# Last PLE layer and final norm split into two token halves, with dense weights re-laid into per-column slabs on the host

A Trainium2 kernel in raw Bass for eight cores, reviewed for correctness before it was run.

## The reference

~~~python
import jax, jax.numpy as jnp
from jax import lax
import numpy as np
D_MODEL = 2048
BATCH = 4
SEQ = 2048
DEPTH = 2
DEC_BATCH = 128
DEC_SEQ = 1
PAST_LEN = 16384
PAGE_SIZE = 128
N_MIXERS = 2
CHUNK = 128
E_A = D_MODEL
H_A = 8
DH_A = E_A // H_A
E_B = D_MODEL
CONV_K = 3
D_FF = ((8 * D_MODEL // 3 + 255) // 256) * 256
D_PLE = 256
N_A = (DEPTH + 1) // 2
N_B = DEPTH // 2
EPS = 1e-6
kernel_name = "hybrid_gmlp_shortconv_macaron_decode_step"
def _rmsnorm(x, g):
    xf = x.astype(jnp.float32)
    y = xf * lax.rsqrt(jnp.mean(xf * xf, axis=-1, keepdims=True) + EPS)
    return (y * g.astype(jnp.float32)).astype(x.dtype)
def _layernorm(x, g, b):
    xf = x.astype(jnp.float32)
    mu = jnp.mean(xf, axis=-1, keepdims=True)
    var = jnp.mean(jnp.square(xf - mu), axis=-1, keepdims=True)
    y = (xf - mu) * lax.rsqrt(var + EPS)
    return (y * g.astype(jnp.float32) + b.astype(jnp.float32)).astype(x.dtype)
def _swiglu(x, w_gate, w_up, w_down):
    return (jax.nn.silu(x @ w_gate) * (x @ w_up)) @ w_down
def _chunk_gmlp_mixer(a, w_in, ln_g, ln_b, w_s, b_s, w_out):
    n, L, _ = a.shape
    c = min(L, CHUNK)
    z = jax.nn.gelu(a @ w_in)
    u, v = jnp.split(z, 2, axis=-1)
    v = _layernorm(v, ln_g, ln_b)
    mask = jnp.tril(jnp.ones((c, c), dtype=bool))
    w = w_s[:, :c, :c]
    w = jnp.where(mask[None], w, jnp.zeros_like(w)).astype(v.dtype)
    vg = v.reshape(n, L // c, c, H_A, DH_A)
    s = jnp.einsum('hts,nkshd->nkthd', w, vg) + b_s[:, :c].T.astype(v.dtype)[None, None, :, :, None]
    y = u * s.reshape(n, L, E_A)
    return y @ w_out, v
def _short_conv_mixer(a, conv_state, w_in, w_conv, w_out):
    L = a.shape[1]
    bg, cg, xh = jnp.split(a @ w_in, 3, axis=-1)
    ci = cg * xh
    xp = jnp.concatenate([conv_state.astype(ci.dtype), ci], axis=1)
    co = w_conv[0] * xp[:, 0:L]
    for k in range(1, CONV_K):
        co = co + w_conv[k] * xp[:, k:k + L]
    return (bg * co) @ w_out, xp[:, L:]
def _trunk(x, p, conv_state, W):
    h = x
    conv_new, v_new = [], []
    for i in range(DEPTH):
        h = h + 0.5 * _swiglu(_rmsnorm(h, W['ffn1_norm'][i]), W['ffn1_w_gate'][i], W['ffn1_w_up'][i], W['ffn1_w_down'][i])
        a = _rmsnorm(h, W['mix_norm'][i])
        j = i // N_MIXERS
        if i % N_MIXERS == 0:
            m, v = _chunk_gmlp_mixer(a, W['a_w_in'][j], W['a_ln_g'][j], W['a_ln_b'][j], W['a_w_s'][j], W['a_b_s'][j], W['a_w_out'][j])
            v_new.append(v)
        else:
            st = conv_state[j] if conv_state is not None else jnp.zeros((x.shape[0], CONV_K - 1, E_B), x.dtype)
            m, st_new = _short_conv_mixer(a, st, W['c_w_in'][j], W['c_w_conv'][j], W['c_w_out'][j])
            conv_new.append(st_new)
        h = h + m
        h = h + 0.5 * _swiglu(_rmsnorm(h, W['ffn2_norm'][i]), W['ffn2_w_gate'][i], W['ffn2_w_up'][i], W['ffn2_w_down'][i])
        gate = jax.nn.sigmoid(_rmsnorm(h, W['ple_norm'][i]) @ W['ple_w_gate'][i])
        h = h + gate * (p[i] @ W['ple_w_proj'][i])
    y = _rmsnorm(h, W['final_norm'])
    return y, jnp.stack(conv_new), jnp.stack(v_new)
def setup_inputs(seed: int = 0) -> dict:
    key = jax.random.key(seed)
    ks = iter(jax.random.split(key, 40))
    def nrm(shape, scale):
        return jax.random.normal(next(ks), shape, jnp.float32) * scale
    def gain(shape):
        return 1.0 + 0.05 * jax.random.normal(next(ks), shape, jnp.float32)
    return {
        "x_prompt": nrm((BATCH, SEQ, D_MODEL), 1.0),
        "x_sample": nrm((DEC_BATCH, DEC_SEQ, D_MODEL), 1.0),
        "state_conv": nrm((N_B, DEC_BATCH, CONV_K - 1, E_B), 1.0),
        "p_prompt": nrm((DEPTH, BATCH, SEQ, D_PLE), 1.0),
        "p_sample": nrm((DEPTH, DEC_BATCH, DEC_SEQ, D_PLE), 1.0),
        "ffn1_norm": gain((DEPTH, D_MODEL)),
        "ffn1_w_gate": nrm((DEPTH, D_MODEL, D_FF), D_MODEL ** -0.5),
        "ffn1_w_up": nrm((DEPTH, D_MODEL, D_FF), D_MODEL ** -0.5),
        "ffn1_w_down": nrm((DEPTH, D_FF, D_MODEL), D_FF ** -0.5),
        "mix_norm": gain((DEPTH, D_MODEL)),
        "a_w_in": nrm((N_A, D_MODEL, 2 * E_A), D_MODEL ** -0.5),
        "a_ln_g": gain((N_A, E_A)),
        "a_ln_b": nrm((N_A, E_A), 0.02),
        "a_w_s": nrm((N_A, H_A, CHUNK, CHUNK), CHUNK ** -0.5),
        "a_b_s": 1.0 + nrm((N_A, H_A, CHUNK), 0.1),
        "a_w_out": nrm((N_A, E_A, D_MODEL), E_A ** -0.5),
        "c_w_in": nrm((N_B, D_MODEL, 3 * E_B), D_MODEL ** -0.5),
        "c_w_conv": nrm((N_B, CONV_K, E_B), CONV_K ** -0.5),
        "c_w_out": nrm((N_B, E_B, D_MODEL), E_B ** -0.5),
        "ffn2_norm": gain((DEPTH, D_MODEL)),
        "ffn2_w_gate": nrm((DEPTH, D_MODEL, D_FF), D_MODEL ** -0.5),
        "ffn2_w_up": nrm((DEPTH, D_MODEL, D_FF), D_MODEL ** -0.5),
        "ffn2_w_down": nrm((DEPTH, D_FF, D_MODEL), D_FF ** -0.5),
        "ple_norm": gain((DEPTH, D_MODEL)),
        "ple_w_gate": nrm((DEPTH, D_MODEL, D_MODEL), D_MODEL ** -0.5),
        "ple_w_proj": nrm((DEPTH, D_PLE, D_MODEL), D_PLE ** -0.5),
        "final_norm": gain((D_MODEL,)),
    }
def reference(x_prompt, x_sample, state_conv, p_prompt, p_sample,
              ffn1_norm, ffn1_w_gate, ffn1_w_up, ffn1_w_down,
              mix_norm, a_w_in, a_ln_g, a_ln_b, a_w_s, a_b_s, a_w_out,
              c_w_in, c_w_conv, c_w_out,
              ffn2_norm, ffn2_w_gate, ffn2_w_up, ffn2_w_down,
              ple_norm, ple_w_gate, ple_w_proj, final_norm):
    W = {
        'ffn1_norm': ffn1_norm, 'ffn1_w_gate': ffn1_w_gate, 'ffn1_w_up': ffn1_w_up, 'ffn1_w_down': ffn1_w_down,
        'mix_norm': mix_norm, 'a_w_in': a_w_in, 'a_ln_g': a_ln_g, 'a_ln_b': a_ln_b,
        'a_w_s': a_w_s, 'a_b_s': a_b_s, 'a_w_out': a_w_out,
        'c_w_in': c_w_in, 'c_w_conv': c_w_conv, 'c_w_out': c_w_out,
        'ffn2_norm': ffn2_norm, 'ffn2_w_gate': ffn2_w_gate, 'ffn2_w_up': ffn2_w_up, 'ffn2_w_down': ffn2_w_down,
        'ple_norm': ple_norm, 'ple_w_gate': ple_w_gate, 'ple_w_proj': ple_w_proj, 'final_norm': final_norm,
    }
    y_prompt, new_conv_prompt, _ = _trunk(x_prompt, p_prompt, None, W)
    y_sample, new_conv_sample, new_chunk_v_sample = _trunk(x_sample, p_sample, state_conv, W)
    return (y_prompt, y_sample, new_conv_prompt, new_conv_sample, new_chunk_v_sample)
~~~

## The kernel before

This version passed the check below.

Parts that the change does not touch are left out, as marked.

~~~python
import contextlib
import numpy as np
import concourse.bass as bass
import concourse.mybir as mybir
from concourse.bass_utils import run_bass_kernel_spmd
F32 = mybir.dt.float32
BF16 = mybir.dt.bfloat16
F16 = mybir.dt.float16
AF = mybir.ActivationFunctionType
ALU = mybir.AluOpType
D = 2048
DFF = 5632
NCH = 16
NF = 44
DPLE = 256
NMAIN = 1024
NEXT = 2
NSAMP = 16
C_EXT = NMAIN
C_SAMP = NMAIN + NEXT
NTOK = C_SAMP + NSAMP
TH = 1044
NH = TH // 2
NS = NH // 2
TT = [(0, 348), (348, 348), (696, 348)]
GROUPS = [(0, 512), (512, 512), (1024, TH - 1024)]
PIECES = [(0, 8), (8, 16), (16, 24), (24, 34), (34, 44)]
KP = 8
MAXJ = 5
SMAX = 64.0
EPS = 1e-6
N_CORES = 8
SCRATCH = 4096
PAGE = 32
NPAGE = 229376 // PAGE
G_FFN1, G_MIX, G_FFN2, G_PLE = 0, 2, 4, 6
G_LNG, G_LNB, G_WC = 8, 9, 10
G_FIN = 13
G_W0 = 14
NGRP = 15
# ... lines 41 to 55 left out
class Sync:
# ... lines 57 to 69 left out
    def _sem(self, key, name):
        if key not in self.sems:
            self.sems[key] = self.es.enter_context(self.nc.semaphore(name))
# ... lines 73 to 76 left out
        return self.sems[key]
    def _learn(self, eng, k, v):
        kn = self.known[eng]
        if kn.get(k, 0) < v:
            kn[k] = v
        for k2, v2 in self.seen[k].get(v, {}).items():
            if kn.get(k2, 0) < v2:
                kn[k2] = v2
    def _waits(self, eng, rs, ws):
        deps = {}
        for k in self.sems:
            lw, rd = self.last_w[k], self.readers[k]
            v = 0
            for a, b in rs:
                v = max(v, int(lw[a:b].max()))
            for a, b in ws:
                v = max(v, int(lw[a:b].max()), int(rd[a:b].max()))
            if v:
                deps[k] = v
        self._wait_all(eng, deps)
    def _wait_all(self, eng, deps):
        kn = self.known[eng]
        for k, v in deps.items():
            if k == "pe" and eng == "pe":
                continue
            if kn.get(k, 0) >= v:
                continue
            self.engs[eng].wait_ge(self.sems[k], v)
            self._learn(eng, k, v)
    def _record(self, key, val, eng, rs, ws):
        self.seen[key][val] = dict(self.known[eng])
        for a, b in rs:
            self.readers[key][a:b] = val
        for a, b in ws:
            for k in self.sems:
                self.last_w[k][a:b] = 0
                self.readers[k][a:b] = 0
            self.last_w[key][a:b] = val
    @staticmethod
    def _spans(aps):
        return [s for ap in aps for s in span_of(ap)]
    def op(self, eng, reads, writes, emit):
        rs, ws = self._spans(reads), self._spans(writes)
        self._waits(eng, rs, ws)
        inst = emit()
        self.cnt[eng] += 1
        inst.then_inc(self.sems[eng], 1)
        self._record(eng, self.cnt[eng], eng, rs, ws)
    def dma(self, queue, reads, writes, semkey, emit):
        rs, ws = self._spans(reads), self._spans(writes)
        self._sem(semkey, "s_" + "_".join(str(k) for k in semkey))
        self._waits(queue, rs, ws)
        inst = emit()
        self.cnt[semkey] += 16
        inst.then_inc(self.sems[semkey], 16)
        self._record(semkey, self.cnt[semkey], queue, rs, ws)
        self.dma_events[semkey] = self.cnt[semkey]
    def finish(self):
        deps = {e: self.cnt[e] for e in ("pe", "act", "dve", "pool") if self.cnt[e] > 0}
        deps.update(self.dma_events)
        self._wait_all("sp", deps)
def build_program():
    nc = bass.Bass("TRN2", target_bir_lowering=False, dynamic_dma_scratch_size=SCRATCH)
    def din(name, shape):
        return nc.dram_tensor(name, list(shape), F32, kind="ExternalInput").ap()
    def dout(name, shape):
        return nc.dram_tensor(name, list(shape), F32, kind="ExternalOutput").ap()
    xin = din("xin", (NCH, 128, TH))
    pin = din("pin", (2, 128, 2 * TH))
    stc = din("stc", (NSAMP, 2, D))
    stin = din("stin", (128, 32 * NSAMP))
    cols = din("cols", (128, NGRP * 16))
    identd = din("ident", (128, 128))
    trid = din("tri", (128, 128))
    wd = {}
    for nm in ("ffn1", "ffn2"):
        for l in range(2):
            wd[nm, "g", l] = din("%s_g%d" % (nm, l), (NF // 2, 128, 4096))
            wd[nm, "u", l] = din("%s_u%d" % (nm, l), (NF // 2, 128, 4096))
            wd[nm, "d", l] = din("%s_d%d" % (nm, l), (DFF * D,))
    wd["a_in"] = din("a_w_in", (1, D, 2 * D))
    wd["a_out"] = din("a_w_out", (1, D, D))
    wd["c_in"] = din("c_w_in", (1, D, 3 * D))
    wd["c_out"] = din("c_w_out", (1, D, D))
    wd["ple_g"] = din("ple_w_gate", (2, D, D))
    wd["ple_p"] = din("ple_w_proj", (2, DPLE, D))
    wst_in = din("wst_in", (128, 8 * 128))
    a_b_s = din("a_b_s", (1, 8, 128))
    y_out = dout("y", (NCH, 128, TH))
    nc_out = dout("ncn", (128, NCH * 18))
    ncs_out = dout("ncs", (NSAMP, D))
    vs_out = dout("vs", (128, NCH * NSAMP))
    at = [(nc.sbuf_base + 31) // 32 * 32]
    def place(size):
        a = at[0]
        at[0] = a + (size + 31) // 32 * 32
        assert at[0] <= nc.sbuf_usable_end, at[0]
        return a
    names = {}
    def view(name, shape, dt, off):
        names[name] = names.get(name, 0) + 1
        return nc.alloc_sbuf_tensor_at("%s_v%d" % (name, names[name]), [128] + list(shape), dt, offset=off)
    def new(name, shape, dt):
        size = (2 if dt in (BF16, F16) else 4)
        for n in shape:
            size *= n
        return view(name, shape, dt, place(size))
    colt = new("colt", [NGRP * 16], F32)
    ident_b = new("ident_b", [128], BF16)
    ones_f = new("ones_f", [128], F32)
    ones_b = new("ones_b", [128], BF16)
    mean_f = new("mean_f", [128], F32)
    mean_b = new("mean_b", [128], BF16)
    mean_q = new("mean_q", [128], BF16)
    sq3 = new("sq3", [NCH, TH - 1024], BF16)
    h = new("h", [NCH, TH], F32)
    XB = 7 * KP * NH * 2
    HB = 7 * MAXJ * NH * 2
    XNB = NCH * TH * 2
    VB = (TH * 4 + 31) // 32 * 32
    HV = (NH * 4 + 31) // 32 * 32
    ARENA_SIZE = XB + XNB + VB
    AR = place(ARENA_SIZE)
    W0 = place(36864)
    RAW = {0: W0, 1: W0 + 20480, 2: W0 + 28672}
    NEW = {1: W0 + 8192, 0: W0 + 14336}
    SLOT = [W0, W0 + 4096, W0 + 8192]
    MI = place(0)
    MISC_SIZE = nc.sbuf_usable_end - MI
    rstdF = view("rstdF", [TH], F32, MI)
    sF = view("sF", [TH], F32, MI + VB)
    NT = 5
    tbuf = [view("tb", [NH], F32, MI + 2 * VB + i * HV) for i in range(NT)]
    b12 = view("b12", [NH], F16, MI + 2 * VB + NT * HV)
    sgr = view("sgr", [2, TH], F16, MI + VB)
    SQC = (MI + MISC_SIZE - VB) // 32 * 32
    s2 = view("s2", [TH], F32, SQC)
    assert 2 * VB + NT * HV + NH * 2 <= MISC_SIZE
    assert 2 * VB + NT * HV + HV <= MISC_SIZE, (MISC_SIZE, 2 * VB + NT * HV + HV, VB, HV)
    sqs_ffn = [view("sqt", [TH], BF16, MI + 2 * VB + (NT - 2 + i) * HV) for i in range(3)]
    sqs_std = [view("sqt", [TH], BF16, MI + 2 * VB + i * HV) for i in range(2)]
    sq_last = view("sqt", [TH], BF16, W0 + 20480)
    acc_ffn = view("acc", [TH], F32, MI + VB)
    acc_std = view("acc", [TH], F32, W0 + 20480)
    acc_ple = view("acc", [TH], F32, W0 + 28672)
    def x_ops(off):
        return view("xop", [7, KP, NH], F16, AR + off)
    def h_ops(off):
        return view("hop", [7, MAXJ, NH], F16, AR + off)
    plan = []
    def plan_std(name, l, k0, nk, c0):
        plan.append(("std", name, l, k0, nk, c0))
    def plan_ffn(nm, l):
        for f0, f1 in PIECES:
# ... lines 231 to 233 left out
            for d in range(NCH // 2):
                plan.append(("ffn", nm, "d", l, (f1 - f0) // 2, (f0, d)))
    def plan_ple(l):
        for d in range(NCH):
            plan_std("ple_g", l, 0, 16, d * 128)
            plan_std("ple_p", l, 0, 2, d * 128)
    plan_ffn("ffn1", 0)
    for c in range(NCH):
        plan_std("a_in", 0, 0, 16, D + c * 128)
    for c in range(NCH):
        plan_std("a_in", 0, 0, 16, c * 128)
    for d in range(NCH):
        plan_std("a_out", 0, 0, 16, d * 128)
    plan_ffn("ffn2", 0)
    plan_ple(0)
    plan_ffn("ffn1", 1)
    for c in range(NCH):
        plan_std("c_in", 0, 0, 16, D + c * 128)
        plan_std("c_in", 0, 0, 16, 2 * D + c * 128)
        plan_std("c_in", 0, 0, 16, c * 128)
    for d in range(NCH):
        plan_std("c_out", 0, 0, 16, d * 128)
    plan_ffn("ffn2", 1)
    plan_ple(1)
    with contextlib.ExitStack() as es:
        S = Sync(nc, es)
        E = es.enter_context
        ps = E(nc.psum_tensor("ps", [128, 8, 512], F32))
        psb = ps[:].bitcast(BF16)
        def bank(b, n=512, p=128):
            return ps[0:p, b, 0:n]
        PA, PB, S0, S1 = [0, 1, 2], [3, 4, 5], 6, 7
        def gcol(g, c):
            return colt[:, g * 16 + c:g * 16 + c + 1]
        def tt(eng, out, a, b, op):
            e = S.engs[eng]
            S.op(eng, [a, b], [out], lambda: e.tensor_tensor(out=out, in0=a, in1=b, op=op))
        def stt(eng, out, a, scalar, b, op0, op1, more=()):
            e = S.engs[eng]
            S.op(eng, [a, b, *more], [out], lambda: e.scalar_tensor_tensor(
                out=out, in0=a, scalar=scalar, in1=b, op0=op0, op1=op1))
        def tsc(eng, out, a, scalar, op, more=()):
            e = S.engs[eng]
            S.op(eng, [a, *more], [out], lambda: e.tensor_scalar(out=out, in0=a, scalar1=scalar, scalar2=None, op0=op))
        def act(out, a, func, more=(), **kw):
            S.op("act", [a, *more], [out], lambda: nc.scalar.activation(out=out, in_=a, func=func, **kw))
        def load(key, out, src, **kw):
            S.dma("sp", [], [out], key, lambda: nc.sync.dma_start(out=out, in_=src, **kw))
        def store(key, dst, a):
            S.dma("sp", [a], [], key, lambda: nc.sync.dma_start(out=dst, in_=a))
        load(("cst", 0), colt[:], cols)
        for t, v in ((ones_f, 1.0), (ones_b, 1.0), (mean_f, 1.0 / D), (mean_b, 1.0 / D), (mean_q, 4.0 / D)):
            S.op("dve", [], [t[:]], lambda t=t, v=v: nc.vector.memset(t[:], v))
        wst = {"issued": 0, "used": 0, "nstd": 0, "nffn": 0}
        place_of = {}
        owner = np.full(NPAGE, -1, np.int32)
        def own(ap, i):
            return all((owner[a:b] == i).all() for a, b in span_of(ap))
        def wissue(early=None):
            i = wst["issued"] if early is None else early
            ent = plan[i]
            if i in place_of:
                wst["issued"] += 1
                return
            if ent[0] == "std":
                _, name, l, k0, nk, c0 = ent
                if plan[i - 1][0] == "ffn":
                    wst["nstd"] = 0
                s = wst["nstd"] % 3
                wst["nstd"] += 1
                t = view("wsl", [16, 128], BF16, SLOT[s])
                src = wd[name][l].rearrange("(k p) c -> p k c", p=128)[:, k0:k0 + nk, c0:c0 + 128]
                dst, key = t[:, 0:nk, :], ("wl", s)
            else:
                _, nm, kind, l, nk, j = ent
                if i == 0 or plan[i - 1][0] == "std":
                    wst["nffn"] = 0
                n = wst["nffn"]
                wst["nffn"] += 1
                s = (2, 0, 1)[n % 3]
                t = view("raw", [4, nk, 128], F16, RAW[s])
                if kind == "d":
                    f0, d = j
                    src = bass.AP(wd[nm, "d", l].tensor, f0 * 128 * D + d * nk * 512 * 128, [[nk * 512, 128], [1, nk * 512]])
                else:
                    src = wd[nm, kind, l][j]
                dst, key = t[:].rearrange("p a k c -> p (a k c)"), ("wr", s)
            S.dma("pool", [], [dst], key, lambda: nc.gpsimd.dma_start(out=dst, in_=src))
            for a, b in span_of(dst):
                owner[a:b] = i
            place_of[i] = t
            if early is None:
                wst["issued"] += 1
        def wpump(upto):
            while wst["issued"] < min(len(plan), upto + 1):
                i = wst["issued"]
                if i > 0 and plan[wst["used"]][0] != plan[i][0] and not (plan[i][0] == "ffn" and plan[i - 1][0] == "std"):
                    return
                wissue()
        def wget(*ent):
            i = wst["used"]
            if i + 4 < len(plan) and plan[i + 4][0] == "ffn" and plan[i + 3][0] == "std":
                wissue(i + 4)
            assert plan[i] == ent, (i, plan[i], ent)
# ... lines 338 to 341 left out
            return t
        def mm_group(ws, nk, rhs, pset, tile_major=False, mid=None):
            def run(ks, tis):
                def emit():
                    last = None
                    for k in ks:
                        for ti in tis:
                            t0, tn = TT[ti]
                            last = nc.tensor.matmul(ps[:, pset[ti], 0:tn], lhsT=ws[:, k, :], rhs=rhs[:, k, t0:t0 + tn],
                                                    start=(k == 0), stop=(k == nk - 1))
                    return last
                S.op("pe", [ws[:, ks[0]:ks[-1] + 1, :]] + [rhs[:, k, TT[ti][0]:TT[ti][0] + TT[ti][1]] for k in ks for ti in tis],
                     [ps[:, pset[ti], 0:TT[ti][1]] for ti in tis], emit)
            if tile_major:
                for ti in range(3):
                    run(list(range(nk - 1)), [ti])
                    run([nk - 1], [ti])
            elif mid is not None:
                run(list(range(nk - 4)), [0, 1, 2])
                mid()
                for k in range(nk - 4, nk):
                    run([k], [0, 1, 2])
            else:
                run(list(range(nk)), [0, 1, 2])
        def evac3(fn):
            for ti, (t0, tn) in enumerate(TT):
                fn(ti, t0, tn)
        nst = {"spec": None, "acc": None}
        def norm_sq(c):
            sq = sq_last if c == NCH - 1 else sqs_std[c % 2]
            act(sq[:, 0:1024], h[:, c, 0:1024], AF.Square)
            act(sq3[:, c, :], h[:, c, 1024:TH], AF.Square)
        def norm_mm(c, lhs=None, banks=(S0, S1), c0=0, c1=NCH - 1):
            sq = sq_last if c == NCH - 1 else sqs_std[c % 2]
            lhs = mean_b if lhs is None else lhs
            for b, t0 in zip(banks, (0, 512)):
                S.op("pe", [sq[:, t0:t0 + 512], lhs[:]], [bank(b)], lambda b=b, t0=t0: nc.tensor.matmul(
                    bank(b), lhsT=lhs[:], rhs=sq[:, t0:t0 + 512], start=(c == c0), stop=(c == c1)))
        def norm_mm3(b, lhs, n):
# ... lines 381 to 387 left out
        def acc_sq(c):
# ... lines 389 to 393 left out
            tt("dve", nst["acc"][:], sq[:], nst["acc"][:], ALU.add)
        def make_xn(c, eng="act"):
            kind, g, dst = nst["spec"]
            if eng == "act":
# ... lines 398 to 442 left out
        def norm_root():
# ... lines 444 to 447 left out
            if kind == "std":
                tsc("dve", sF[:], rstdF[:], SMAX, ALU.min)
                act(s2[:], sF[:], AF.Square)
        def norm_all():
            norm_sums()
            norm_root()
# ... lines 454 to 476 left out
        def h2(ap):
            return ap.rearrange("p (a b) -> p a b", a=2)
        def product(lhs, rhs, s, nk, start, ks=None, each=False):
            ks = list(range(nk)) if ks is None else ks
            def emit(sub):
                last = None
                for k in sub:
# ... lines 484 to 521 left out
        def unit(ent, rhs, evac, early=None, first=False, joint=False):
# ... lines 523 to 527 left out
            L = {1: raw[:, 0], 2: raw[:, 1], 7: raw[:, 2], 4: raw[:, 3], 5: nw[:, 0], 6: nw[:, 1], 3: nw[:, 2]}
            R = {1: rhs[:, 0], 2: rhs[:, 1], 3: rhs[:, 2], 4: rhs[:, 3], 5: rhs[:, 4], 6: rhs[:, 5], 7: rhs[:, 6]}
# ... lines 530 to 533 left out
            X, Y, W = (fst["free"].pop(0) for _ in range(3))
# ... lines 535 to 596 left out
        def ffn(nm, l, xo, ho):
# ... lines 598 to 640 left out
            def hq(d2, q):
                mi, ni = quarter[q]
                return h[:, 2 * d2 + mi, ni * NH:(ni + 1) * NH]
            def early_down(d2):
                def early(q, t):
                    tt("pool" if q == 3 else "dve", hq(d2, q), t[:], hq(d2, q), ALU.add)
                return early
            def acc_pair(d2):
                a, b = sqs_ffn[2 * d2 % 3], sqs_ffn[(2 * d2 + 1) % 3]
                if d2 == 0:
                    tt("dve", acc_ffn[:], a[:], b[:], ALU.add)
                else:
                    tt("dve", a[:], a[:], b[:], ALU.add)
                    tt("dve", acc_ffn[:], a[:], acc_ffn[:], ALU.add)
            def evac_down(d2, final):
                def evac(q, t, psl):
                    hh = hq(d2, q)
                    tt("dve", h2(hh), psl, h2(hh), ALU.add)
                    if not final:
                        return
# ... lines 661 to 665 left out
                def done(d):
                    act(sqs_ffn[d % 3][:], h[:, d, :], AF.Square)
                    h_next(d)
                return evac
            start = True
            for f0, f1 in PIECES:
                final = f1 == NF
# ... lines 673 to 676 left out
                for d2 in range(NCH // 2):
                    if d2 == 0:
                        flush()
                        if final:
                            nst["acc"] = acc_ffn
                            fst["nt"] = NT - 2
                    unit(("ffn", nm, "d", l, (f1 - f0) // 2, (f0, d2)), ho, evac_down(d2, final), early=early_down(d2),
# ... lines 684 to 687 left out
            run("late")
            nst["pend"] = ("std", "acc")
        def ple(l, xn, pT, mode):
            sig = [view("sig", [TH], F32, NEW[0] + i * VB) for i in range(2)]
            tmp = view("pletmp", [TH], F32, NEW[0] + 2 * VB)
            for d in range(NCH):
                ws = wget("std", "ple_g", l, 0, 16, d * 128)
                mm_group(ws, 16, xn, PA, tile_major=d > 0, mid=norm_all if d == 0 else None)
                if d > 0 and mode == "pe":
                    norm_mm(d - 1)
                sb = sig[d % 2]
                evac3(lambda ti, t0, tn: tt("dve", sb[:, t0:t0 + tn], bank(PA[ti], tn), rstdF[:, t0:t0 + tn], ALU.mult))
                act(sb[:], sb[:], AF.Sigmoid)
                ws = wget("std", "ple_p", l, 0, 2, d * 128)
                mm_group(ws, 2, pT, PB)
                nst["acc"] = acc_ple
                evac3(lambda ti, t0, tn: tt("dve", tmp[:, t0:t0 + tn], bank(PB[ti], tn), sb[:, t0:t0 + tn], ALU.mult))
                tt("dve", h[:, d, :], tmp[:], h[:, d, :], ALU.add)
                if d == NCH - 1 and l == 0:
                    ffn_begin()
                h_next(d)
                if mode == "pe":
                    norm_sq(d)
                else:
                    acc_sq(d)
            nst["pend"] = ("ffn", mode)
        def gmlp_setup(step, wmT, bias2, wsn, bsb, ident_f, tri_f):
            if step == 0:
                load(("g", 0), wsn[:].rearrange("p h t -> p (h t)"), wst_in)
                load(("g", 1), bsb[:].rearrange("p h t -> p (h t)"), bass.AP(a_b_s.tensor, 0, [[0, 128], [1, 8 * 128]]))
                load(("cst", 1), ident_f[:], identd)
                load(("cst", 2), tri_f[:], trid)
            elif step == 2:
                S.op("dve", [ident_f[:]], [ident_b[:]], lambda: nc.vector.tensor_copy(out=ident_b[:], in_=ident_f[:]))
                for hh in range(8):
                    tt("dve", wmT[:, hh, :], wsn[:, hh, :], tri_f[:], ALU.mult)
            elif step == 3:
                def emit():
                    last = None
                    for hh in range(8):
                        last = nc.tensor.matmul(ps[:, (S0, S1)[hh // 4], (hh % 4) * 128:(hh % 4 + 1) * 128], lhsT=ones_b[:],
                                                rhs=wmT[:, hh, :], start=True, stop=True)
                    return last
                S.op("pe", [wmT[:], ones_b[:]], [bank(S0), bank(S1)], emit)
                for c in range(NCH):
                    hh = c // 2
                    stt("dve", bias2[:, c, :], ps[:, (S0, S1)[hh // 4], (hh % 4) * 128:(hh % 4 + 1) * 128], gcol(G_LNB, c),
                        bsb[:, hh, :], ALU.mult, ALU.add, more=[gcol(G_LNB, c)])
        def gmlp(xn, buf2, off):
            g = [off]
            def gt(name, shape, dt=F32):
                size = 2 if dt in (BF16, F16) else 4
                for n in shape:
                    size *= n
                t = view(name, shape, dt, AR + g[0])
                g[0] += (size + 31) // 32 * 32
                return t
# ... lines 745 to 754 left out
            assert g[0] <= off + 25056, g[0]
            w = NEW[0]
            wmT = view("wmT", [8, 128], BF16, w)
            bias2 = view("bias2", [NCH, 128], F32, w + 2048)
# ... lines 759 to 762 left out
            for c in range(NCH):
                ws = wget("std", "a_in", 0, 0, 16, D + c * 128)
                pset = PA if c % 2 == 0 else PB
                mm_group(ws, 16, xn, pset, tile_major=(c == 1), mid=norm_all if c == 0 else None)
                pmb = ug[c % 2]
                evac3(lambda ti, t0, tn: tt("dve", pmb[:, t0:t0 + tn], bank(pset[ti], tn), rstdF[:, t0:t0 + tn], ALU.mult))
                act(buf2[:, c, 0:C_SAMP], pmb[:, 0:C_SAMP], AF.Gelu_apprx_tanh)
                act(vsf[:, c, 0:16], pmb[:, C_SAMP:NTOK], AF.Gelu_apprx_tanh)
                act(vsf[:, c, 16:32], vsf[:, c, 0:16], AF.Square)
                S.op("pool", [], [buf2[:, c, NTOK:TH]], lambda: nc.gpsimd.memset(buf2[:, c, NTOK:TH], 0.0))
                gmlp_setup(c, wmT, bias2, wsn, bsb, ident_f, tri_f)
            NU = 10
            homes = [AR + off + 20832, AR + off + 20832 + HV, AR + ARENA_SIZE - VB] + \
                [MI + 2 * VB + i * HV for i in range(4)] + [w + 10240 + i * HV for i in range(5)]
            assert g[0] <= off + 20832, g[0] - off
            uT = [view("uT", [TH], F16, a) for a in homes[:NU]]
            def chunk_n(j):
                return 128 if j < 8 else NEXT
            def turn(j):
                c0, jj, n = j * 128, j % 2, chunk_n(j)
                pv = [psb[:, b, :] for b in (S0, S1)]
                def emit_tr():
                    last = None
                    for c in range(NCH):
                        last = nc.tensor.transpose(out=pv[c // 8][0:n, (c % 8) * 128:(c % 8 + 1) * 128],
# ... lines 788 to 876 left out
        def sconv(xn, buf2, off):
            g = [off]
            def ct(name, shape):
                t = view(name, shape, F32, AR + g[0])
                size = 4
# ... lines 882 to 897 left out
            for c in range(NCH):
                w0, w1, w2 = gcol(G_WC, c), gcol(G_WC + 1, c), gcol(G_WC + 2, c)
                PX, PY = (PA, PB) if c % 2 == 0 else (PB, PA)
# ... lines 901 to 907 left out
                cb = cib[c % 2]
                def ev(ti, t0, tn):
                    nm = min(t0 + tn, C_SAMP) - t0
                    tt("dve", cb[:, 2 + t0:2 + t0 + nm], bank(PY[ti], nm), cgs[:, t0:t0 + nm], ALU.mult)
# ... lines 912 to 918 left out
                stt("dve", coe[:, C_SAMP:NTOK], stT[:, 16 + c, :], w1, coe[:, C_SAMP:NTOK], ALU.mult, ALU.add)
                stt("dve", coe[:, 0:C_SAMP], cb[:, 1:1 + C_SAMP], w1, coe[:, 0:C_SAMP], ALU.mult, ALU.add)
                stt("dve", coe[:, C_SAMP:NTOK], cit[:, c, 2:18], w2, coe[:, C_SAMP:NTOK], ALU.mult, ALU.add)
                stt("dve", coe[:, 0:C_SAMP], cb[:, 2:2 + C_SAMP], w2, coe[:, 0:C_SAMP], ALU.mult, ALU.add)
                tt("dve", coe[:, 0:NTOK], coe[:, 0:NTOK], rstdF[:, 0:NTOK], ALU.mult)
                ws = wget("std", "c_in", 0, 0, 16, c * 128)
                mm_group(ws, 16, xn, PX)
                evac3(lambda ti, t0, tn: tt("dve", buf2[:, c, t0:t0 + tn], bank(PX[ti], tn), coe[:, t0:t0 + tn], ALU.mult))
            store(("o", "ncn"), nc_out, cit[:].rearrange("p c n -> p (c n)"))
        X0, XA = x_ops(0), x_ops(ARENA_SIZE - XB)
        H0, HA = h_ops(XB), h_ops(0)
        for c in range(NCH):
            if c % 2 == 0:
                load(("x", c), h[:, c, :], xin[c])
            else:
                S.dma("pool", [], [h[:, c, :]], ("x", c), lambda c=c: nc.gpsimd.dma_start(out=h[:, c, :], in_=xin[c]))
            if c == 3:
                wpump(0)
        S._wait_all("pool", {("x", 11): 16})
        wpump(1)
        nst["spec"] = ("ffn", G_FFN1, X0)
        for c in range(NCH):
            norm_sq(c)
# ... lines 942 to 944 left out
            if c == 3:
                norm_mm3(2, mean_q, 4)
                for b, (t0, tn) in enumerate(GROUPS):
                    act(sF[:, t0:t0 + tn], bank(b, tn), AF.Ln, bias=EPS)
                act(sF[:], sF[:], AF.Exp, scale=-0.5)
                tsc("dve", sF[:], sF[:], SMAX, ALU.min)
                act(s2[:], sF[:], AF.Square)
                make_xt(0)
            if c % 2 == 1 and c > 1:
                make_xt(c // 2)
            if c == 7:
                ffn_begin()
        nst["pend"] = ("ffn", "pe")
        def load_p(l, off):
            t = view("pT", [2, TH], BF16, AR + off)
            S.dma("pool", [], [t[:]], ("p", l), lambda: nc.gpsimd.dma_start(out=t[:].rearrange("p a n -> p (a n)"), in_=pin[l]))
            return t
        def xn_at(off):
            return view("xn", [NCH, TH], BF16, AR + off)
        def buf_at(off):
            return view("buf", [NCH, TH], BF16, AR + off)
        xn = xn_at(0)
        nst["spec"] = ("std", G_MIX, xn)
        ffn("ffn1", 0, X0, H0)
        buf2 = buf_at(XB)
        gmlp(xn, buf2, XNB)
        nst["spec"] = ("ffn", G_FFN2, X0)
        out_proj("a_out", buf2)
        xn = xn_at(0)
        nst["spec"] = ("std", G_PLE, xn)
        ffn("ffn2", 0, X0, H0)
        pT = load_p(0, XNB)
        nst["spec"] = ("ffn", G_FFN1 + 1, XA)
        ple(0, xn, pT, "pe")
        off = ARENA_SIZE - XB
        xn = xn_at(off)
        nst["spec"] = ("std", G_MIX + 1, xn)
        ffn("ffn1", 1, XA, HA)
        buf2 = buf_at(0)
        sconv(xn, buf2, off + XNB)
        nst["spec"] = ("ffn", G_FFN2 + 1, XA)
        out_proj("c_out", buf2)
        xn = xn_at(off)
        nst["spec"] = ("std", G_PLE + 1, xn)
        ffn("ffn2", 1, XA, HA)
        pT = load_p(1, off + XNB)
        nst["spec"] = ("fin", G_FIN, None)
        ple(1, xn, pT, "acc")
        assert wst["used"] == len(plan)
        nst["pend"] = ("fin", "acc")
        norm_all()
        yo = [view("yo", [TH], F32, AR + i * VB) for i in range(16)]
        for c in range(2, NCH, 3):
            act(yo[c][:], h[:, c, :], AF.Copy, more=[gcol(G_FIN, c)], scale=gcol(G_FIN, c))
        for c in range(NCH):
            if c % 3 == 2:
                tt("pool", yo[c][:], yo[c][:], rstdF[:], ALU.mult)
            else:
                stt("dve", yo[c][:], h[:, c, :], gcol(G_FIN, c), rstdF[:], ALU.mult, ALU.mult, more=[gcol(G_FIN, c)])
            store(("o", "y", c), y_out[c], yo[c][:])
        S.finish()
    return nc
_CACHE = {}
def _get_program():
    if "nc" not in _CACHE:
        _CACHE["nc"] = build_program()
    return _CACHE["nc"]
def pair_blocks(w):
    k, m = w.shape
    a = w.reshape(k // 256, 2, 128, m // 256, 2, 128)
    return np.ascontiguousarray(a.transpose(3, 2, 4, 1, 0, 5)).reshape(m // 256, 128, -1)
def down_blocks(w):
    return np.concatenate([pair_blocks(w[f0 * 128:f1 * 128]).reshape(-1) for f0, f1 in PIECES])
def kernel(x_prompt, x_sample, state_conv, p_prompt, p_sample,
           ffn1_norm, ffn1_w_gate, ffn1_w_up, ffn1_w_down,
           mix_norm, a_w_in, a_ln_g, a_ln_b, a_w_s, a_b_s, a_w_out,
           c_w_in, c_w_conv, c_w_out,
           ffn2_norm, ffn2_w_gate, ffn2_w_up, ffn2_w_down,
           ple_norm, ple_w_gate, ple_w_proj, final_norm):
    f = lambda a: np.ascontiguousarray(np.asarray(a, dtype=np.float32))
    x_prompt, x_sample, state_conv, p_prompt, p_sample = map(f, (x_prompt, x_sample, state_conv, p_prompt, p_sample))
    def colform(v):
        return f(v).reshape(16, 128).T
    groups = [None] * NGRP
    for l in range(2):
        groups[G_FFN1 + l] = colform(ffn1_norm[l])
        groups[G_MIX + l] = colform(mix_norm[l])
        groups[G_FFN2 + l] = colform(ffn2_norm[l])
        groups[G_PLE + l] = colform(ple_norm[l])
    groups[G_LNG] = colform(a_ln_g[0])
    groups[G_LNB] = colform(a_ln_b[0])
    groups[G_FIN] = colform(final_norm)
    for k in range(3):
        groups[G_WC + k] = colform(c_w_conv[0, k])
    groups[G_W0] = np.tile(np.concatenate([f(a_w_s)[0, :, 0, 0], f(a_b_s)[0, :, 0]]), (128, 1))
    cols = np.ascontiguousarray(np.concatenate(groups, axis=1))
    ident = np.eye(128, dtype=np.float32)
    tri = np.triu(np.ones((128, 128), dtype=np.float32))
    shared = {
        "cols": cols, "ident": ident, "tri": tri,
        "a_w_in": f(a_w_in), "a_w_out": f(a_w_out), "c_w_in": f(c_w_in), "c_w_out": f(c_w_out),
        "ple_w_gate": f(ple_w_gate), "ple_w_proj": f(ple_w_proj),
        "a_b_s": f(a_b_s),
        "wst_in": np.ascontiguousarray(f(a_w_s)[0].transpose(2, 0, 1)).reshape(128, -1),
    }
    for nm, wg, wu, wdn in (("ffn1", ffn1_w_gate, ffn1_w_up, ffn1_w_down), ("ffn2", ffn2_w_gate, ffn2_w_up, ffn2_w_down)):
        for l in range(2):
            shared["%s_g%d" % (nm, l)] = pair_blocks(f(wg)[l])
            shared["%s_u%d" % (nm, l)] = pair_blocks(f(wu)[l])
            shared["%s_d%d" % (nm, l)] = down_blocks(f(wdn)[l])
    in_maps = []
    for c in range(N_CORES):
        b, half = c // 2, c % 2
        xin = np.zeros((TH, D), np.float32)
        pin = np.zeros((2, TH, DPLE), np.float32)
        lo = half * NMAIN
        xin[0:NMAIN] = x_prompt[b, lo:lo + NMAIN]
        pin[:, 0:NMAIN] = p_prompt[:, b, lo:lo + NMAIN]
        if half == 0:
            xin[C_EXT:C_SAMP] = x_prompt[b, NMAIN:NMAIN + NEXT]
            pin[:, C_EXT:C_SAMP] = p_prompt[:, b, NMAIN:NMAIN + NEXT]
        xin[C_SAMP:NTOK] = x_sample[c * 16:(c + 1) * 16, 0]
        pin[:, C_SAMP:NTOK] = p_sample[:, c * 16:(c + 1) * 16, 0]
        m = dict(shared)
        m["xin"] = np.ascontiguousarray(xin.T).reshape(NCH, 128, TH)
        m["pin"] = np.ascontiguousarray(pin.reshape(2, TH, 2, 128).transpose(0, 3, 2, 1)).reshape(2, 128, 2 * TH)
        st = np.ascontiguousarray(state_conv[0, c * 16:(c + 1) * 16])
        m["stc"] = st
        m["stin"] = np.ascontiguousarray(st.reshape(16, 2, NCH, 128).transpose(3, 1, 2, 0)).reshape(128, -1)
        in_maps.append(m)
    nc = _get_program()
    res = run_bass_kernel_spmd(nc, in_maps, core_ids=list(range(N_CORES)))
    r = res.results
    y_prompt = np.zeros((4, 2048, D), np.float32)
    y_sample = np.zeros((128, 1, D), np.float32)
    ncp = np.zeros((1, 4, 2, D), np.float32)
    ncs = np.zeros((1, 128, 2, D), np.float32)
    vs = np.zeros((1, 128, 1, D), np.float32)
    for c in range(N_CORES):
        b, half = c // 2, c % 2
        y = r[c]["y"].reshape(D, TH).T
        tail = r[c]["ncn"].reshape(128, NCH, 18).transpose(2, 1, 0).reshape(18, D)
        if half == 0:
            y_prompt[b, 0:C_SAMP] = y[0:C_SAMP]
# ... lines 1089 to 1093 left out
        ncs[0, c * 16:(c + 1) * 16, 1] = tail[2:18]
        vs[0, c * 16:(c + 1) * 16, 0] = r[c]["vs"].reshape(128, NCH, NSAMP).transpose(2, 1, 0).reshape(NSAMP, D)
    return (y_prompt, y_sample, ncp, ncs, vs)
~~~

## The change

The dense weights are rearranged on the host into one contiguous `[128, k]` slab per 128 output columns, so each weight load reads one long run per partition. The second PLE layer runs in two passes over 522-token halves and streams its weights twice. The final RMSNorm, scaling and stores of the first half can then proceed under the matmuls of the second half, leaving only half of that work as a tail.

~~~diff
--- before.py
+++ after.py
@@ -153,14 +153,14 @@
         for l in range(2):
             wd[nm, "g", l] = din("%s_g%d" % (nm, l), (NF // 2, 128, 4096))
             wd[nm, "u", l] = din("%s_u%d" % (nm, l), (NF // 2, 128, 4096))
             wd[nm, "d", l] = din("%s_d%d" % (nm, l), (DFF * D,))
-    wd["a_in"] = din("a_w_in", (1, D, 2 * D))
-    wd["a_out"] = din("a_w_out", (1, D, D))
-    wd["c_in"] = din("c_w_in", (1, D, 3 * D))
-    wd["c_out"] = din("c_w_out", (1, D, D))
-    wd["ple_g"] = din("ple_w_gate", (2, D, D))
-    wd["ple_p"] = din("ple_w_proj", (2, DPLE, D))
+    wd["a_in"] = din("a_w_in", (1, 2 * NCH, 128, D))
+    wd["a_out"] = din("a_w_out", (1, NCH, 128, D))
+    wd["c_in"] = din("c_w_in", (1, 3 * NCH, 128, D))
+    wd["c_out"] = din("c_w_out", (1, NCH, 128, D))
+    wd["ple_g"] = din("ple_w_gate", (2, NCH, 128, D))
+    wd["ple_p"] = din("ple_w_proj", (2, NCH, 128, DPLE))
     wst_in = din("wst_in", (128, 8 * 128))
     a_b_s = din("a_b_s", (1, 8, 128))
     y_out = dout("y", (NCH, 128, TH))
     nc_out = dout("ncn", (128, NCH * 18))
@@ -254,8 +254,9 @@
     for d in range(NCH):
         plan_std("c_out", 0, 0, 16, d * 128)
     plan_ffn("ffn2", 1)
     plan_ple(1)
+    plan_ple(1)
     with contextlib.ExitStack() as es:
         S = Sync(nc, es)
         E = es.enter_context
         ps = E(nc.psum_tensor("ps", [128, 8, 512], F32))
@@ -301,10 +302,10 @@
                     wst["nstd"] = 0
                 s = wst["nstd"] % 3
                 wst["nstd"] += 1
                 t = view("wsl", [16, 128], BF16, SLOT[s])
-                src = wd[name][l].rearrange("(k p) c -> p k c", p=128)[:, k0:k0 + nk, c0:c0 + 128]
-                dst, key = t[:, 0:nk, :], ("wl", s)
+                src = wd[name][l][c0 // 128]
+                dst, key = t[:, 0:nk, :].rearrange("p k c -> p (k c)"), ("wl", s)
             else:
                 _, nm, kind, l, nk, j = ent
                 if i == 0 or plan[i - 1][0] == "std":
                     wst["nffn"] = 0
@@ -710,8 +711,87 @@
                     norm_sq(d)
                 else:
                     acc_sq(d)
             nst["pend"] = ("ffn", mode)
+        def ple_last(xn, pT):
+            l = 1
+            sig = [view("sig", [TH], F32, NEW[0] + i * VB) for i in range(2)]
+            tmp = view("pletmp", [TH], F32, NEW[0] + 2 * VB)
+            yo = [[view("yo", [NH], F32, AR + i * HV) for i in range(NCH)]] * 2
+            t = s2
+            def group(ws, nk, rhs, banks, a, ks):
+                for ti, b in enumerate(banks):
+                    c0 = a + ti * NS
+                    for sub in ks:
+                        def emit(sub=sub):
+                            last = None
+                            for k in sub:
+                                last = nc.tensor.matmul(bank(b, NS), lhsT=ws[:, k, :], rhs=rhs[:, k, c0:c0 + NS],
+                                                        start=(k == 0), stop=(k == nk - 1))
+                            return last
+                        S.op("pe", [ws[:, sub[0]:sub[-1] + 1, :]] + [rhs[:, k, c0:c0 + NS] for k in sub], [bank(b, NS)], emit)
+            def last_norm(p):
+                a = p * NH
+                sl = slice(a, a + NH)
+                for b, c0 in ((S0, a), (S1, a + NS)):
+                    S.op("pe", [acc_ple[:, c0:c0 + NS], mean_f[:]], [bank(b, NS)], lambda b=b, c0=c0: nc.tensor.matmul(
+                        bank(b, NS), lhsT=mean_f[:], rhs=acc_ple[:, c0:c0 + NS], start=True, stop=True))
+                for b, c0 in ((S0, a), (S1, a + NS)):
+                    tsc("dve", sF[:, c0:c0 + NS], bank(b, NS), EPS, ALU.add)
+                act(rstdF[:, sl], sF[:, sl], AF.Ln)
+                act(rstdF[:, sl], rstdF[:, sl], AF.Exp, scale=-0.5)
+                act(t[:, sl], rstdF[:, sl], AF.Square, scale=0.5 ** 0.5)
+                act(rstdF[:, sl], rstdF[:, sl], AF.Copy, scale=-1.0)
+                tt("dve", sF[:, sl], sF[:, sl], t[:, sl], ALU.mult)
+                stt("dve", rstdF[:, sl], sF[:, sl], -1.5, rstdF[:, sl], ALU.add, ALU.mult)
+            def scaled(p, c):
+                act(yo[p][c][:], h[:, c, p * NH:(p + 1) * NH], AF.Copy, more=[gcol(G_FIN, c)], scale=gcol(G_FIN, c))
+            def output(p, c, eng):
+                sl = slice(p * NH, (p + 1) * NH)
+                if eng == "pool":
+                    tt("pool", yo[p][c][:], yo[p][c][:], rstdF[:, sl], ALU.mult)
+                else:
+                    stt("dve", yo[p][c][:], h[:, c, sl], gcol(G_FIN, c), rstdF[:, sl], ALU.mult, ALU.mult,
+                        more=[gcol(G_FIN, c)])
+                store(("o", "y", p, c), y_out[c][:, sl], yo[p][c][:])
+            every = [list(range(15)), [15]]
+            for p in range(2):
+                a = p * NH
+                sl = slice(a, a + NH)
+                for d in range(NCH):
+                    ws = wget("std", "ple_g", l, 0, 16, d * 128)
+                    banks = (0, 1) if d % 2 == 0 else (2, 3)
+                    if d == 0:
+                        group(ws, 16, xn, banks, a, [list(range(12))])
+                        norm_all() if p == 0 else last_norm(0)
+                        group(ws, 16, xn, banks, a, [[k] for k in range(12, 16)])
+                    else:
+                        group(ws, 16, xn, banks, a, every)
+                    sb = sig[d % 2]
+                    for b, c0 in zip(banks, (a, a + NS)):
+                        tt("dve", sb[:, c0:c0 + NS], bank(b, NS), rstdF[:, c0:c0 + NS], ALU.mult)
+                    act(sb[:, sl], sb[:, sl], AF.Sigmoid)
+                    ws = wget("std", "ple_p", l, 0, 2, d * 128)
+                    group(ws, 2, pT, (4, 5), a, [[0, 1]])
+                    for b, c0 in ((4, a), (5, a + NS)):
+                        tt("dve", tmp[:, c0:c0 + NS], bank(b, NS), sb[:, c0:c0 + NS], ALU.mult)
+                    tt("dve", h[:, d, sl], tmp[:, sl], h[:, d, sl], ALU.add)
+                    if d == 0:
+                        act(acc_ple[:, sl], h[:, d, sl], AF.Square)
+                    else:
+                        sq = sqs_std[d % 2]
+                        act(sq[:, 0:NH], h[:, d, sl], AF.Square)
+                        tt("dve", acc_ple[:, sl], sq[:, 0:NH], acc_ple[:, sl], ALU.add)
+                    if p == 1:
+                        for c in ([d - 2] if 2 <= d < 14 else [2 * d - 16, 2 * d - 15] if d >= 14 else []):
+                            if c % 2:
+                                scaled(0, c)
+                            output(0, c, "pool" if c % 2 else "dve")
+                    if p == 1 and d >= 6 and d % 3 == 0:
+                        scaled(1, d - 4)
+            last_norm(1)
+            for c in range(NCH):
+                output(1, c, "pool" if c in (2, 5, 8, 11) else "dve")
         def gmlp_setup(step, wmT, bias2, wsn, bsb, ident_f, tri_f):
             if step == 0:
                 load(("g", 0), wsn[:].rearrange("p h t -> p (h t)"), wst_in)
                 load(("g", 1), bsb[:].rearrange("p h t -> p (h t)"), bass.AP(a_b_s.tensor, 0, [[0, 128], [1, 8 * 128]]))
@@ -988,21 +1068,10 @@
         nst["spec"] = ("std", G_PLE + 1, xn)
         ffn("ffn2", 1, XA, HA)
         pT = load_p(1, off + XNB)
         nst["spec"] = ("fin", G_FIN, None)
-        ple(1, xn, pT, "acc")
+        ple_last(xn, pT)
         assert wst["used"] == len(plan)
-        nst["pend"] = ("fin", "acc")
-        norm_all()
-        yo = [view("yo", [TH], F32, AR + i * VB) for i in range(16)]
-        for c in range(2, NCH, 3):
-            act(yo[c][:], h[:, c, :], AF.Copy, more=[gcol(G_FIN, c)], scale=gcol(G_FIN, c))
-        for c in range(NCH):
-            if c % 3 == 2:
-                tt("pool", yo[c][:], yo[c][:], rstdF[:], ALU.mult)
-            else:
-                stt("dve", yo[c][:], h[:, c, :], gcol(G_FIN, c), rstdF[:], ALU.mult, ALU.mult, more=[gcol(G_FIN, c)])
-            store(("o", "y", c), y_out[c], yo[c][:])
         S.finish()
     return nc
 _CACHE = {}
 def _get_program():
@@ -1012,8 +1081,11 @@
 def pair_blocks(w):
     k, m = w.shape
     a = w.reshape(k // 256, 2, 128, m // 256, 2, 128)
     return np.ascontiguousarray(a.transpose(3, 2, 4, 1, 0, 5)).reshape(m // 256, 128, -1)
+def slabs(w):
+    l, k, m = w.shape
+    return np.ascontiguousarray(w.reshape(l, k // 128, 128, m // 128, 128).transpose(0, 3, 2, 1, 4)).reshape(l, m // 128, 128, k)
 def down_blocks(w):
     return np.concatenate([pair_blocks(w[f0 * 128:f1 * 128]).reshape(-1) for f0, f1 in PIECES])
 def kernel(x_prompt, x_sample, state_conv, p_prompt, p_sample,
            ffn1_norm, ffn1_w_gate, ffn1_w_up, ffn1_w_down,
@@ -1041,10 +1113,10 @@
     ident = np.eye(128, dtype=np.float32)
     tri = np.triu(np.ones((128, 128), dtype=np.float32))
     shared = {
         "cols": cols, "ident": ident, "tri": tri,
-        "a_w_in": f(a_w_in), "a_w_out": f(a_w_out), "c_w_in": f(c_w_in), "c_w_out": f(c_w_out),
-        "ple_w_gate": f(ple_w_gate), "ple_w_proj": f(ple_w_proj),
+        "a_w_in": slabs(f(a_w_in)), "a_w_out": slabs(f(a_w_out)), "c_w_in": slabs(f(c_w_in)), "c_w_out": slabs(f(c_w_out)),
+        "ple_w_gate": slabs(f(ple_w_gate)), "ple_w_proj": slabs(f(ple_w_proj)),
         "a_b_s": f(a_b_s),
         "wst_in": np.ascontiguousarray(f(a_w_s)[0].transpose(2, 0, 1)).reshape(128, -1),
     }
     for nm, wg, wu, wdn in (("ffn1", ffn1_w_gate, ffn1_w_up, ffn1_w_down), ("ffn2", ffn2_w_gate, ffn2_w_up, ffn2_w_down)):
~~~

## The check

The check is the build for the chip, then a run in the instruction-level simulator with its race detector on. The run must end, and the outputs must be finite and agree with the reference within bounds. The ways it can end:

A. it passes
B. a data race: two accesses to the same memory (SBUF, PSUM or DRAM) that nothing orders, a PSUM bank conflict among them
C. a semaphore race: a wait that different increments can meet, or an increment or clear that is not ordered with a wait and can change what the wait sees
D. deadlock or hang: instructions wait on each other for ever, whether the build finds the cycle, the simulator stops, or the run times out
E. NaN or inf turns up in an output or on the way
F. wrong values: finite, but they differ from the reference by more than the check allows
G. a read of memory that was never written or still holds another tile's data, or an access out of bounds
H. the build refuses the kernel: no space, an operand or instruction that the hardware rules do not allow, or a check of the builder such as low-precision accumulation
I. the chip stops the program with an error

## The review, before the run

**Slab layout.** `slabs` transposes (l, kk, p, mm, c) to (l, mm, p, kk, c), so row p of slab mm holds `w[kk*128+p, mm*128+c]` in kk-major order. That is what the old rearranged slice put into `t[p, k, c]`. Every visible `plan_std` call has k0 = 0, so dropping k0 is harmless. Shapes agree: `a_in` has 32 slabs of 2048, `c_in` 48, and `ple_p` 16 of 256, which matches nk = 2. The fp32-to-bf16 cast stays on the gpsimd queue, which the Trainium skill's DMA page requires.

**Plan.** The second `plan_ple(1)` supplies 32 more entries. The loop asks for `ple_g`, `ple_p` for d = 0..15 twice, so `plan[i] == ent` and `used == len(plan)` hold. No ffn entry follows, so the `i + 4` early issue stays silent.

**Weight slots.** Three slots still rotate. The two-slab load into a slot waits for the readers of its pages. The new `group` declares `ws[:, sub[0]:sub[-1]+1, :]`, so the k = 15 reader stays recorded for the next full load. One DMA is in flight per `("wl", s)`.

**SBUF map.** XB = 58464, XNB = 33408, VB = 4192, so the arena is 96064 and xn starts at 37600. The sixteen `yo` tiles of 2112 bytes end at 33792, below xn and pT, which the second pass still reads. `acc_ple` (W0+28672) clears `tmp`, which ends at W0+26896. `s2` lies above both `sqs_std` buffers.

**Shared `yo`.** `[[...]] * 2` gives both halves the same tiles. `output(0, c)` runs at d = c+2 for c = 0..11, then c = 12, 13 at d = 14 and c = 14, 15 at d = 15, covering all sixteen. `scaled(1, c)` writes c = 2, 5, 8, 11 at d = 6, 9, 12, 15, after their first-half outputs at d = 4, 7, 10, 13. The write waits for the store because `store` records `[a]` as a read under its own key. At the end Pool takes exactly those four channels.

**`rstdF`.** `norm_all` fills all 1044 columns with the PLE norm. `last_norm(0)`, in pass 1 at d = 0, overwrites columns 0–521 only, after their last PLE use. Pass 1 reads 522–1043 until `last_norm(1)`. `acc_ple` half 0 is complete after pass 0, d = 15.

**Half boundary.** Byte 2088 falls inside a 32-byte page. Page tracking then adds waits and loses none, because a writer waits for everything on the page before `_record` clears it. Waits always name earlier-emitted work, so no cycle arises.

**PSUM.** Gate products use banks 0/1 and 2/3, projection 4/5, the sums of `last_norm` 6/7. Each accumulation has its own bank, so a `start` cannot clear another group's bits; the skill's PSUM page makes that clear bank-wide. At d = 0, k = 0..11 runs, then the norm, then k = 12..15. The old code ran `norm_all` with banks 0–2 open, so it avoids 0 and 1. All slices start at column 0, so reader and writer spans overlap and are ordered.

**Numerics.** `last_norm` takes v = mean + EPS, r = exp(-0.5 ln v), t = 0.5 r². It ends with (v·t − 1.5)(−r) = r(1.5 − 0.5 v r²), a correct Newton step. Padding columns at zero give v = 1e-6, which is finite.

**Uninitialised reads.** `acc_ple` is seeded by a Square at d = 0 of each pass. Pool reads `yo` only after `scaled`.

**Semaphores.** Stores now use 32 keys instead of 16. The visible total is roughly 70, well under the 256 the skill's overview gives.

**Least trust.** The aliased `yo` tiles, and the unseen bank choice inside `norm_sums`. The first closes by the d-by-d count, the second by the old caller's open banks. The odd width of 261 in an fp32 matmul is a minor build risk; operands stay aligned to their element size.

Chances: A 88%, B 3%, C 1%, D 1%, E 1%, F 2%, G 1%, H 2%, I 1%.

Forecast: A

## The result

The version passed the check. It also gave the right result on a Trainium2 chip.

## Which parts matter

Each of these was run through the same check:

- the change without its part at lines 157 to 162 (from `wd["a_in"] = din("a_w_in", (1, D, 2 * D))`) of the kernel before: was refused by the build ("AssertionError: in_.size() = 4096, out.size() = 262144 in_.shape = (4096,), out.shape = (128, 2048) /   line 333, in wpump: wissue() /   line 322, in wissue: S.dma("pool", [], [dst], key, lambda: nc.gpsimd.dma_start(out=dst, in_=src))")
- the change without its part at lines 258 to 258 (from `with contextlib.ExitStack() as es:`) of the kernel before: was refused by the build ("IndexError: list index out of range /   line 1078, in _get_program: _CACHE["nc"] = build_program() /   line 1071, in build_program: ple_last(xn, pT)")

## Why

The change holds because three things agree: the weight layout between host and kernel, the doubled plan between `plan_ple` and `ple_last`, and the emission order on buffers that two passes share. The runs with a part left out decide only the first two, and only in part.

**Layout.** `slabs` puts `w[kk*128+p, mm*128+c]` in row p of slab mm, at position kk*128+c. `src = wd[name][l][c0 // 128]` picks that slab, and the destination is flattened as `"p k c -> p (k c)"`, the same order. With the old declarations the build stops at the load: the source has 4096 elements and the destination 262144. That proves the declaration and the load belong together. A wrong axis order in `slabs`, with sizes equal, would not meet that test and would give wrong values (not run).

**Plan.** `ple_last` asks for `ple_g` and `ple_p` sixteen times in each of two passes. Without the second `plan_ple(1)` the build ends inside `ple_last` with `IndexError: list index out of range`. The innermost frame is not printed; `plan[i]` in `wget`, past the end at the first request of the second pass, fits it.

**Shared `yo`.** Both halves use one set: `[[view("yo", [NH], F32, AR + i * HV) for i in range(NCH)]] * 2`. `Sync` orders accesses by the order in which they are emitted, so that order must be right. In pass 1 the first-half outputs of channels 2, 5, 8, 11 come at d = 4, 7, 10, 13. `scaled(1, d - 4)` writes those channels at d = 6, 9, 12, 15. `store` records `[a]` as a read under its own key, so the rewrite waits for the store. With `d - 1` instead, d = 6 would scale channel 5 for the second half before `output(0, 5)` at d = 7, whose `scaled(0, 5)` overwrites it; the final Pool multiply would then use first-half data (not run).

**Why one set.** Sixteen tiles of 2112 bytes end at 33792, and `xn` starts at 37600. A second set placed straight after would have its channel 2 at 38016, inside `xn`, which is still being read after d = 6. The tracker would order that write behind earlier reads, but later matmuls would read output data (not run).

**`rstdF`.** `last_norm(0)` writes only `sl = slice(a, a + NH)`, columns 0 to 521. Pass 1 still needs the PLE factor in columns 522 to 1043 until `last_norm(1)`. A full-width write there would replace it with values from an `acc_ple` half not yet built (not run).

**PSUM.** The first norm in each pass comes between k = 11 and k = 12, while banks 0 and 1 are open. `last_norm` uses S0 and S1, banks 6 and 7. The Trainium skill's page "PSUM — Partial Sum Buffer" says a first matmul clears the written bits of the whole bank in the quadrants it touches. So a sum in bank 0 or 1 would spoil the gate product: in the gate's own columns it would replace the partial sum and the later gate matmuls would add to the norm's sum, and in other columns of the bank it would clear the gate's bits, so that the later gate matmuls would overwrite the partial sum (not run).

**Numerics.** With v = mean + EPS and r = exp(-0.5 ln v), the lines form (0.5·v·r² − 1.5)·(−r) = r(1.5 − 0.5·v·r²), a Newton step for the inverse root.

**Not settled.** `span_of` and the body of `norm_sums` are left out, so the page tracking and the bank choice in the first norm are inferred from the versions that passed. No run varies the `yo` order, the half boundary or the Newton step.

## On a chip

A simulator pass alone leaves open whether the hardware agrees; here the version also gave the right result on a Trainium2 chip, as the result states. Whether the two-pass form is faster than the old one stays open, because nothing shown gives a time.

## The review in hindsight

The forecast was right. The step that decided it was the count under "Shared `yo`": first-half outputs at d = c+2 against "`scaled(1, c)` writes c = 2, 5, 8, 11 at d = 6, 9, 12, 15", joined to the line in `store` that records the read. That closed the most dangerous reuse with trip numbers. The SBUF map, showing that `yo` ends below `xn`, closed the other one.

One small gap is real. The review does not trace what the first `norm_all` in `ple_last` sums. The old `ple` and the new function differ in when the accumulator is named: the old one set `nst["acc"] = acc_ple` after its first norm, the new one never does. The lines `nst["acc"] = acc_ffn` and `nst["pend"] = ("std", "acc")` in `ffn` indicate that the first norm still takes the FFN's accumulator, though the body of `norm_sums` is left out, while `last_norm` names `acc_ple` directly. Stating this would have closed that hand-over too.

## What to carry to other kernels

When a loop is split into passes that reuse buffers, write down for each shared tile the trip of its last use in one pass and of its first write in the next. A tracker that derives waits from emission order orders the accesses it is told of, but it does not restore a value overwritten too early in that order.
When streamed weights change layout or are streamed twice, change the host array, the declaration, the load and the plan together. In the runs above, leaving out the declaration or the plan entry was refused by the build; a permutation with equal sizes has no such guard, so check the axis order by index.
When a norm is computed in the middle of an open accumulation, check that its sums go to other PSUM banks.
